# A change to a kernel

A Trainium2 kernel in Tile for eight cores. Each change is traced through the code before it is run; then its result is given, and at the end why.

## The inputs

From the reference program:

~~~python
D_MODEL = 1024
BATCH = 1
SEQ = 256
DEPTH = 1
CHUNK = 64
Q_BLOCK = 128
POOL_WINDOWS = (2, 4, 8, 16)
N_POOL_GROUPS = len(POOL_WINDOWS)
POOL_WIDTH = D_MODEL // 2
POOL_GROUP = POOL_WIDTH // N_POOL_GROUPS
N_HEADS = 4
HEAD_DIM = D_MODEL // 16
V_HEAD_DIM = 2 * HEAD_DIM
QK_WIDTH = N_HEADS * 2 * HEAD_DIM
ATTN_WIDTH = N_HEADS * V_HEAD_DIM
ROT_DIM = HEAD_DIM // 4
ROPE_THETA = 500000.0
N_BRANCHES = 2
IN_WIDTH = POOL_WIDTH + 2 * QK_WIDTH + ATTN_WIDTH + N_BRANCHES * D_MODEL
N_EXPERTS = 32
TOP_K = 4
D_EXPERT = D_MODEL
SWIGLU_LIMIT = 7.0
SWIGLU_ALPHA = 1.702
NORM_EPS = 1e-6
kernel_name = "hybrid_pool_diffattn_moe_block"
_drawn_inputs = setup_float32
def setup_float32(seed: int = 0) -> dict:
    key = jax.random.key(0)
    ks = jax.random.split(key, 26)
    f32 = jnp.float32
    nrm = lambda k, shape, sc: jax.random.normal(k, shape, f32) * sc
    L, D, E, F = DEPTH, D_MODEL, N_EXPERTS, D_EXPERT
    return {
        "x": nrm(ks[0], (BATCH, SEQ, D), 1.0),
        "mix_norm_g": 1.0 + nrm(ks[1], (L, D), 0.05),
        "w_in": nrm(ks[2], (L, D, IN_WIDTH), D ** -0.5),
        "b_branch_gate": nrm(ks[3], (L, N_BRANCHES * D), 0.02),
        "pool_w": nrm(ks[4], (L, N_POOL_GROUPS, POOL_GROUP, POOL_GROUP), POOL_GROUP ** -0.5),
        "pool_scale": 1.0 + nrm(ks[5], (L, POOL_WIDTH), 0.1),
        "pool_up": nrm(ks[6], (L, POOL_WIDTH, D), POOL_WIDTH ** -0.5),
        "q_norm_g": 1.0 + nrm(ks[7], (L, HEAD_DIM), 0.05),
        "k_norm_g": 1.0 + nrm(ks[8], (L, HEAD_DIM), 0.05),
        "lambda_q1": nrm(ks[9], (L, HEAD_DIM), 0.1),
        "lambda_k1": nrm(ks[10], (L, HEAD_DIM), 0.1),
        "lambda_q2": nrm(ks[11], (L, HEAD_DIM), 0.1),
        "lambda_k2": nrm(ks[12], (L, HEAD_DIM), 0.1),
        "subln_g": 1.0 + nrm(ks[13], (L, V_HEAD_DIM), 0.05),
        "attn_up": nrm(ks[14], (L, ATTN_WIDTH, D), ATTN_WIDTH ** -0.5),
        "w_out": nrm(ks[15], (L, D, D), D ** -0.5),
        "ffn_norm_g": 1.0 + nrm(ks[16], (L, D), 0.05),
        "router_w": nrm(ks[17], (L, D, E), D ** -0.5),
        "router_b": nrm(ks[18], (L, E), 0.01),
        "exp_w_gate": nrm(ks[19], (L, E, D, F), D ** -0.5),
        "exp_b_gate": nrm(ks[20], (L, E, F), 0.02),
        "exp_w_up": nrm(ks[21], (L, E, D, F), D ** -0.5),
        "exp_b_up": nrm(ks[22], (L, E, F), 0.02),
        "exp_w_down": nrm(ks[23], (L, E, F, D), F ** -0.5),
        "exp_b_down": nrm(ks[24], (L, E, D), 0.02),
    }
def setup_float32(seed=0):
    import zlib
    import numpy as np
    out = dict(_drawn_inputs(seed))
    spreads = {}
    factors = {'b_branch_gate': 3.16,
     'lambda_k1': 5.419,
     'exp_b_gate': 7.054,
     'exp_b_up': 8.0,
     'exp_b_down': 6.691}
    for name, (base, spread) in spreads.items():
        noise = np.random.default_rng([zlib.crc32(name.encode()), seed]).standard_normal(out[name].shape)
        drawn = base * np.exp(spread * noise) if base else spread * noise
        out[name] = __import__('jax').numpy.asarray(drawn.astype(out[name].dtype))
    for name, factor in factors.items():
        out[name] = (out[name] * factor).astype(out[name].dtype)
    return out
def setup_inputs():
    return {k: jnp.asarray(v).astype(jnp.bfloat16) for k, v in setup_float32(0).items()}
~~~

## The kernel

This version passes the check below. Parts that the changes do not touch are left out, as marked.

~~~python
import numpy as np
import ml_dtypes
import concourse.bass as bass
from concourse import mybir
BF = mybir.dt.bfloat16
F32 = mybir.dt.float32
ALU = mybir.AluOpType
ACTF = mybir.ActivationFunctionType
AX = mybir.AxisListType
ALL8 = ("core_a", "core_b", "hbm")
NE = 4
CAP = 64
THR = 64
EPS = 1e-6
DEPTH = 1 << 20
BLOCKS = ((0, 512), (512, 768), (768, 1024))
def input_shard_spec():
    return {
        "w_out": (None, ALL8[:2], None),
        "pool_up": (None, None, ALL8[:2]),
        "attn_up": (None, None, ALL8[:2]),
        "exp_w_gate": (None, ALL8, None, None),
        "exp_b_gate": (None, ALL8, None),
        "exp_w_up": (None, ALL8, None, None),
        "exp_b_up": (None, ALL8, None),
        "exp_w_down": (None, ALL8, None, None),
        "exp_b_down": (None, ALL8, None),
    }
def _tables():
    bf = ml_dtypes.bfloat16
    core = np.zeros((8, 128, 352), np.float32)
    tok = np.arange(256)
    for c in range(8):
# ... lines 34 to 38 left out
        core[c, :, 0:256] = a.reshape(2, 128, 128).transpose(1, 0, 2).reshape(128, 256)
        core[c, :, 256 + half] = 1.0
        for j in range(8):
            core[c, j, 258 + j] = 1.0
        for k in range(2):
            core[c, 8 + 8 * half + 2 * (c // 2) + k, 266 + k] = 0.5
        core[c, 24 + c // 2, 268] = 1.0
        core[c, :, 269] = c % 4 in (1, 2)
        core[c, :, 270] = c % 4 in (0, 3)
        core[c, :, 271 + c // 4] = 1.0
        core[c, {1: 5, 2: 6}.get(c % 4, 7), 275] = 1.0
        core[c, 2 * half:2 * half + 2, 274] = 1.0
        for h in range(2):
            for i in range(16):
                core[c, 16 * c + i, 288 + 32 * h + 16 * h + i] = 1.0
    com = np.zeros((128, 320), np.float32)
    p = np.arange(128)
# ... lines 56 to 76 left out
def kernel(tc, ins, outs):
# ... lines 78 to 82 left out
    t_m = nc.inline_tensor(m_np, name="t_m")
# ... lines 84 to 87 left out
    with ExitStack() as st:
        cp = st.enter_context(tc.sbuf_pool(name="const", bufs=1))
        rp = st.enter_context(tc.sbuf_pool(name="recv", bufs=1))
        wp = st.enter_context(tc.sbuf_pool(name="wts", bufs=1))
        pp = st.enter_context(tc.psum_pool(name="ps", bufs=1))
        def bank(i, shape, dt=F32, name="pb"):
            return pp.tile(shape, dt, name=f"{name}", tag=f"bank{i}")
        every = rp.tile([128, 8, 128], BF, name="every")
        big = rp.tile([128, 2048], BF, name="big")
        rs1 = rp.tile([128, 2, 1024], BF, name="rs1")
        H2 = rp.tile([128, 2, 1024], BF, name="H2")
        comb4 = rp.tile([128, 2, 4], F32, name="comb4")
        blocks = BLOCKS
        rs2 = [big[:, 0:1024].rearrange("p (h c) -> p h c", h=2)]
        outg = [big[:, 1024:2048].rearrange("p (h c) -> p h c", h=2)]
        rcv = big[:].rearrange("p (r h d) -> p r h d", r=8, h=2)
        rs2 += [rp.tile([128, 2, hi - lo], BF, name=f"rs2_{lo}")[:] for lo, hi in blocks[1:]]
        outg += [rp.tile([128, 2, hi - lo], BF, name=f"outg_{lo}")[:] for lo, hi in blocks[1:]]
        cc = st.enter_context(tc.collective(
            replica_groups=gp, sems=5 + 2 * len(BLOCKS),
            shared_outs=[every[:], big[:], rs1[:], H2[:], comb4[:], *rs2[1:], *outg[1:]]))
        S_Q, S_O, S_R1, S_H, S_C = cc.sems[:5]
        sems2 = [(cc.sems[5 + 2 * b], cc.sems[6 + 2 * b]) for b in range(len(blocks))]
        half_c = cp.tile([128, 8], F32, name="half_c")
        nc.vector.memset(half_c[:], -0.5)
        epsc = cp.tile([128, 1], F32, name="epsc")
        nc.vector.memset(epsc[:], EPS)
        tl = cp.tile([128, 1], F32, name="tl")
        nc.scalar.activation(tl[:], epsc[:], ACTF.Sqrt)
        xt = cp.tile([128, 2, 1024], BF, name="xt", tag="A4", bufs=1)
        xr = ins["x"][0].rearrange("(h p) d -> p h d", p=128)
        for h in range(2):
            nc.sync.dma_start(out=xt[:, h, :], in_=xr[:, h, :])
        com = cp.tile([128, 320], BF, name="com")
        nc.scalar.dma_start(out=com[:], in_=t_com[:, :])
        core = cp.tile([128, 352], BF, name="core")
        nc.sync.dma_start(out=core[:], in_=t_core[bass.ds(pid, 1), :, :].rearrange("o p f -> p (o f)"))
        rows = cp.tile([28, 128], BF, name="rows")
        nc.scalar.dma_start(out=rows[0:8, :], in_=ins["mix_norm_g"][0].rearrange("(a p) -> a p", p=128))
        nc.scalar.dma_start(out=rows[8:24, :], in_=ins["b_branch_gate"][0].rearrange("(a p) -> a p", p=128))
        nc.scalar.dma_start(out=rows[24:28, :], in_=ins["pool_scale"][0].rearrange("(a p) -> a p", p=128))
        rowb = cp.tile([8, 128], BF, name="rowb")
        nc.vector.memset(rowb[:], 0.0)
        ident = com[:, 0:128]
        Lst = com[:, 128:256]
        ones = cp.tile([128, 128], BF, name="ones")
        nc.vector.memset(ones[:], 1.0)
        onesf = cp.tile([128, 128], F32, name="onesf")
        nc.vector.memset(onesf[:], 1.0)
        ebias = cp.tile([128, 2, NE, 128], BF, name="ebias")
        bd = cp.tile([128, 1024], BF, name="bd")
# ... lines 139 to 141 left out
        wx = cp.tile([128, 8, 256], BF, name="wx", tag="q4", bufs=3)
        nc.sync.dma_start(out=wx[:], in_=w_in[:, :, bass.ds((pid % 4) * 512 + (pid // 4) * 256, 256)])
        wg = cp.tile([128, 8, 256], BF, name="wg", tag="q4", bufs=3)
        nc.sync.dma_start(out=wg[:], in_=w_in[:, :, bass.ds((pid % 2) * 1024 + (pid // 2) * 256 + 2048, 256)])
        cf = cp.tile([128, 208], F32, name="cf")
        nc.gpsimd.dma_start(out=cf[:], in_=t_f[:, :])
        iota = cf[:, 64:128]
        msk = cp.tile([4, 512], BF, name="msk")
        nc.gpsimd.dma_start(out=msk[:], in_=t_m[:, :])
        nc.gpsimd.dma_start(out=rowb[5:6, 0:64], in_=ins["q_norm_g"][:, :])
        nc.gpsimd.dma_start(out=rowb[6:7, 0:64], in_=ins["k_norm_g"][:, :])
        nc.gpsimd.dma_start(out=rowb[7:8, 0:64], in_=t_m[0:1, 0:64])
        nc.gpsimd.dma_start(out=rowb[0:1, :], in_=ins["subln_g"][:, :])
        for i, n in enumerate(("lambda_q1", "lambda_k1", "lambda_q2", "lambda_k2")):
            nc.gpsimd.dma_start(out=rowb[1 + i:2 + i, 0:64], in_=ins[n][:, :])
        pw = cp.tile([128, 128], BF, name="pw")
        nc.sync.dma_start(out=pw[:], in_=ins["pool_w"][0, bass.ds(pid // 2, 1)].rearrange("o c d -> c (o d)"))
        up = cp.tile([128, 4, 256], BF, name="up")
        pid_p = nc.gpsimd.partition_id()
        with tc.If(pid_p % 2 == 0) as branch:
            nc.gpsimd.dma_start(out=up[:], in_=ins["pool_up"][0].rearrange("(g p) c -> p g c", p=128))
        with branch.Else():
            nc.gpsimd.dma_start(out=up[:], in_=ins["attn_up"][0].rearrange("(g p) c -> p g c", p=128))
        wo = cp.tile([128, 2, 1024], BF, name="wo", tag="q4", bufs=3)
        nc.sync.dma_start(out=wo[:], in_=ins["w_out"][0].rearrange("(k p) d -> p k d", p=128))
        rw = cp.tile([128, 4, 2, 32], BF, name="rw")
        nc.sync.dma_start(out=rw[:].rearrange("p c j e -> p c (j e)"),
                          in_=ins["router_w"][0].rearrange("(c i j) e -> i c (j e)", c=4, j=2))
        wtiles = {}
        wlast = {}
        dmas = []
        def load(key, shape, src):
            t = wp.tile(shape, BF, name="w_%s_%d_%d_%d" % key, tag="w", bufs=56)
            d = nc.sync.dma_start(out=t[:], in_=src)
            dmas.append((d.ins, shape[1] * shape[2] * 256))
            total = 0
            for prev, size in reversed(dmas):
                total += size
                if total > DEPTH:
                    tc.add_manual_dep(d.ins, prev.name, mybir.DependencyInfo(
                        mybir.DependencyClass.Sync, mybir.DependencyReason.DATA), reason="weight queue depth")
                    break
            wtiles[key] = t
        for e in range(NE):
# ... lines 186 to 193 left out
            else:
                for b, (lo, hi) in enumerate(blocks):
                    cuts = range(0, 9, 1024 // (hi - lo))
                    for f0, f1 in zip(cuts, cuts[1:]):
                        key = ("d", e, f0, 1000 + lo)
                        load(key, [128, f1 - f0, hi - lo], src[:, f0:f1, lo:hi])
                        for f in range(f0, f1):
                            wlast[lo, f] = wtiles[key][:, f - f0, :]
        def wdown(e, f, lo):
            if e < NE - 1:
                return wtiles["d", e, f, 0][:, 0, :], 0
            return wlast[lo, f], lo
        junk = cp.tile([128, 1024], BF, name="junk")
        ss1 = cp.tile([128, 2], F32, name="ss1")
        r1 = cp.tile([128, 2], F32, name="r1")
        def rsqrt_of(dst, ss, n, scale):
            nc.vector.tensor_scalar(dst, ss, scale, EPS, ALU.mult, ALU.add)
            return nc.gpsimd.tensor_tensor(dst, dst, half_c[0:dst.shape[0], 0:n], ALU.pow)
        colsT = cp.tile([128, 11], F32, name="colsT")
        pc = bank(6, [128, 11], name="pc")
        nc.tensor.matmul(pc[:], rows[:], core[0:28, 258:269], start=True, stop=True)
        nc.vector.tensor_copy(colsT[:], pc[:])
        half_f = cp.tile([128, 8], F32, name="half_f")
        nc.vector.tensor_copy(half_f[:, 0:2], core[:, 256:258])
        nc.vector.tensor_copy(half_f[:, 2:8], core[:, 269:275])
        hT = [cp.tile([128, 2, 256], BF, name=f"hT{i}", tag=f"hx{i}", bufs=1) for i in range(4)]
        for a in range(8):
            pt = bank(a % 4, [128, 256], BF, name=f"pt{a}")
            for h in range(2):
                ht = nc.tensor.transpose(pt[:, 128 * h:128 * h + 128], xt[:, h, 128 * a:128 * a + 128], ident)
            if a % 2 == 0:
                hd = nc.vector.tensor_scalar(hT[a // 2][:, a % 2, :], pt[:], colsT[:, a:a + 1], None, ALU.mult)
            else:
                hs = nc.scalar.activation(hT[a // 2][:, a % 2, :], pt[:], ACTF.Copy, scale=colsT[:, a:a + 1])
        def after(d, e):
            tc.add_manual_dep(d.ins, e.ins.name, mybir.DependencyInfo(
                mybir.DependencyClass.NoSync, mybir.DependencyReason.DATA), reason="order")
            return d
        def after_h(d):
            return after(d, hd)
        def warm(n, d, b=7):
            pd = bank(b, [128, 256], name="pd")
            for _ in range(n):
                after(nc.tensor.matmul(pd[:], ones[:], com[:, 0:256], start=True, stop=True), d)
        colsB = cp.tile([128, 8], F32, name="colsB")
        pcb = bank(5, [128, 8], BF, name="pcb")
        nc.tensor.transpose(pcb[:], rowb[:], ident[0:8, 0:8])
        nc.vector.tensor_copy(colsB[:], pcb[:])
        lp = cp.tile([64, 2], F32, name="lp")
        nc.vector.tensor_tensor(lp[:], colsB[0:64, 1:5:2], colsB[0:64, 2:5:2], ALU.mult)
        pls = bank(7, [128, 2], name="pls")
        nc.tensor.matmul(pls[:], onesf[0:64, :], lp[:], start=True, stop=True)
        s16 = cp.tile([8, 128], BF, name="s16")
        nc.vector.tensor_copy(s16[:], core[0:8, 275:276].to_broadcast([8, 128]))
        gq = bank(6, [128, 64], name="gq")
        nc.tensor.matmul(gq[:], s16[:], rowb[:, 0:64], start=True, stop=True)
        s0 = cp.tile([8, 128], BF, name="s0")
        nc.vector.tensor_copy(s0[:], ident[0:8, 0:1].to_broadcast([8, 128]))
        pgs = bank(5, [128, 128], name="pgs")
        nc.tensor.matmul(pgs[:], s0[:], rowb[:], start=True, stop=True)
        gsub = cp.tile([128, 128], F32, name="gsub")
        nc.scalar.mul(gsub[:], pgs[:], 0.8)
        cm = cp.tile([128, 2, 24], F32, name="cm")
        cf16 = cf[:, 0:32].rearrange("p (h k) -> p h k", h=2)
        nc.vector.tensor_scalar(cm[:, :, 0:8], cf16[:, :, 0:8], half_f[:, 2:3], half_f[:, 3:4], ALU.mult, ALU.add)
        nc.vector.tensor_scalar(cm[:, :, 8:16], cf16[:, :, 8:16], half_f[:, 2:3], None, ALU.mult)
        nc.vector.tensor_scalar(cm[:, :, 16:24], cf[:, 192:208].rearrange("p (h k) -> p h k", h=2), half_f[:, 2:3],
                                None, ALU.mult)
        G = cp.tile([128, 2, 4, 64], F32, name="G", tag="t2", bufs=5)
        SN = cp.tile([128, 2, 4, 16], F32, name="SN")
        gq4 = gq[:].unsqueeze(1).to_broadcast([128, 4, 64])
        for h in range(2):
            after_h(nc.vector.tensor_copy(G[:, h], gq4))
# ... lines 267 to 276 left out
        r1q = cp.tile([128, 2], F32, name="r1q")
        nc.vector.tensor_tensor(r1q[:], r1[:], r1[:], ALU.mult)
        nc.vector.tensor_scalar(r1q[:], r1q[:], 1.0 / 64, None, ALU.mult)
        diag = cp.tile([128, 2, 128], F32, name="diag", tag="diag", bufs=1)
        for h in range(2):
            nc.vector.tensor_scalar(diag[:, h, :], ident, r1[:, h:h + 1], None, ALU.mult)
        r1x = cp.tile([128, 2, 2], F32, name="r1x")
        for j in range(2):
            nc.vector.tensor_scalar(r1x[:, :, j], r1[:], half_f[:, 2 + j:3 + j], None, ALU.mult)
        prj = bank(4, [128, 2, 256], name="prj")
        for a in range(8):
            for h in range(2):
                ht = nc.tensor.matmul(prj[:, h, :], hT[a // 2][:, a % 2, 128 * h:128 * h + 128], wx[:, a, :],
                                      start=a == 0 and h == 0, stop=a == 7, skip_group_check=True)
        isel = cp.tile([128, 2, 128], BF, name="isel")
        for h in range(2):
            nc.vector.tensor_scalar(isel[:, h, :], ident, half_f[:, h:h + 1], None, ALU.mult)
        uind = cp.tile([4, 128], BF, name="uind")
        after_h(nc.vector.tensor_scalar(uind[:], msk[:, 0:128], half_f[0:4, 7:8], None, ALU.mult))
        qT = cp.tile([128, 2, 128], BF, name="qT")
        nc.vector.memset(qT[:], 0.0)
        sq = cp.tile([128, 8, 64], F32, name="sq", tag="t2", bufs=5)
        qk4 = prj[:].rearrange("p h (j d) -> p (h j) d", d=64)
        nc.scalar.activation(sq[:], qk4, ACTF.Square)
        ssq = cp.tile([128, 8], F32, name="ssq")
        qn = cp.tile([128, 8, 64], F32, name="qn", tag="t2", bufs=5)
        qr = cp.tile([128, 8, 64], BF, name="qr", tag="qr", bufs=1)
        rt = cp.tile([128, 8, 16], F32, name="rt")
# ... lines 305 to 319 left out
        snd = cp.tile([128, 2, 2, 2, 2, 128], BF, name="snd", tag="B4", bufs=1)
        qrj = qr[:].rearrange("p (h j m) d -> p j h (m d)", h=2, j=2)
        for g in range(2):
            for i in range(2):
                if i == 0:
                    sv = nc.vector.tensor_scalar(snd[:, g, :, i], qrj, half_f[:, 4 + g:5 + g], None, ALU.mult)
                else:
                    sc = nc.scalar.activation(snd[:, g, :, i], qrj, ACTF.Copy, scale=half_f[:, 4 + g:5 + g])
        cc.remote_dma_broadcast_einops(rcv.rearrange("p r h d -> p r (h d)"),
                                       snd[:].rearrange("p g j i h d -> p (g j i) (h d)"), remote_sem=S_Q,
                                       rearrange="R p S f -> S p R f")
        le = cp.tile([128, 2], F32, name="le")
        after(nc.scalar.activation(le[:], pls[:], ACTF.Exp), sc)
        lam = cp.tile([128, 1], F32, name="lam")
        nc.vector.tensor_scalar(lam[:], le[:, 1:2], le[:, 0:1], -0.2, ALU.subtract, ALU.add)
        prb = bank(5, [128, 256], name="prb")
        nc.tensor.matmul(prb[:], onesf[:], diag[:].rearrange("p h t -> p (h t)"), start=True, stop=True)
        rB = cp.tile([128, 256], F32, name="rB", tag="rB", bufs=1)
        nc.scalar.copy(rB[:], prb[:])
        cc.wait_inc(S_Q, 16, acquire=[big[:]])
        pkT = bank(0, [128, 256], name="pkT")
        pqT = bank(1, [128, 128], name="pqT")
# ... lines 342 to 347 left out
        kT = cp.tile([128, 256], BF, name="kT")
# ... lines 349 to 360 left out
        pT = cp.tile([128, 128], BF, name="pT")
# ... lines 362 to 364 left out
        mine = cp.tile([128, 4, 2, 128], BF, name="mine")
        nc.scalar.activation(mine[:, :, 0, :], pyg[:].unsqueeze(1).to_broadcast([128, 4, 128]), ACTF.Copy, scale=colsT[:, 10:11])
        mx = cp.tile([128, 2], F32, name="mx")
        nc.vector.reduce_max(mx[:], psc[:], AX.X)
        nmx = cp.tile([128, 2], F32, name="nmx")
        nc.vector.tensor_scalar(nmx[:], mx[:], -0.125, None, ALU.mult)
        ex = cp.tile([128, 2, 256], BF, name="ex", tag="t1", bufs=1)
        sm = cp.tile([128, 2], F32, name="sm")
        eT = cp.tile([128, 2, 256], BF, name="eT", tag="qr", bufs=1)
# ... lines 374 to 385 left out
        rs = cp.tile([128, 2], F32, name="rs")
        nc.vector.reciprocal(rs[:], sm[:])
        nc.vector.tensor_tensor(rs[:, 1:2], rs[:, 1:2], lam[:], ALU.mult)
        o1 = cp.tile([128, 128], F32, name="o1")
        nc.vector.tensor_scalar(o1[:], po[:, 0, :], rs[:, 0:1], None, ALU.mult)
        nc.vector.scalar_tensor_tensor(o1[:], po[:, 1, :], rs[:, 1:2], o1[:], ALU.mult, ALU.add)
        so = cp.tile([128, 1], F32, name="so")
        nc.scalar.activation(junk[:, 0:128], o1[:], ACTF.Square, accum_out=so[:])
        rsqrt_of(so[:], so[:], 1, 1.0 / 128)
        ob = cp.tile([128, 128], BF, name="ob")
# ... lines 396 to 403 left out
        rb = cp.tile([1, 32], BF, name="rb")
        after(nc.gpsimd.dma_start(out=rb[:], in_=ins["router_b"][:, :]), pow1)
        g2r = cp.tile([4, 256], BF, name="g2r")
        after(nc.gpsimd.dma_start(out=g2r[:], in_=ins["ffn_norm_g"][0].rearrange("(c f) -> c f", c=4)), pow1)
        after(nc.gpsimd.dma_start(out=ebias[0:8, 0], in_=ins["exp_b_gate"][0].rearrange("e (a p) -> a e p", p=128)), pow1)
        after(nc.gpsimd.dma_start(out=ebias[0:8, 1], in_=ins["exp_b_up"][0].rearrange("e (a p) -> a e p", p=128)), pow1)
        after(nc.gpsimd.dma_start(out=bd[0:NE, :], in_=ins["exp_b_down"][0]), pow1)
        blk = cp.tile([128, 8, 64], BF, name="blk")
        nc.vector.tensor_copy(blk[:], ident[:, 0:8].unsqueeze(2).to_broadcast([128, 8, 64]))
        pg = bank(7, [128, 2, 256], name="pg")
        for s in range(2):
            for a in range(8):
                nc.tensor.matmul(pg[:, s, :], wg[:, a, 128 * s:128 * s + 128], hT[a // 2][:, a % 2, :], start=a == 0, stop=a == 7)
        th = cp.tile([128, 2, 256], F32, name="th", tag="t2", bufs=5)
        after(nc.vector.tensor_tensor(th[:], pg[:], rB[:].unsqueeze(1).to_broadcast([128, 2, 256]), ALU.mult), sv)
        for s in range(2):
            nc.scalar.activation(th[:, s, :], th[:, s, :], ACTF.Tanh, bias=colsT[:, 8 + s:9 + s], scale=0.5)
        py = bank(3, [128, 2, 256], name="py")
        cc.wait_inc(S_O, 16, acquire=[every[:]])
        ev = every[:].rearrange("p r f -> p (r f)")
        mT = cp.tile([128, 2, 256], BF, name="mT")
# ... lines 425 to 429 left out
        part = cp.tile([128, 2, 1024], BF, name="part", tag="B4", bufs=1)
# ... lines 431 to 444 left out
        for first in (True, False):
# ... lines 446 to 451 left out
            if first:
                pg2 = bank(1, [128, 256], name="pg2")
                nc.tensor.matmul(pg2[:], msk[:, 384:512], g2r[:], start=True, stop=True)
                g2b = cp.tile([128, 256], F32, name="g2b", tag="diag", bufs=1)
                after(nc.scalar.copy(g2b[:], pg2[:]), mo)
                sumq = cp.tile([128, 4, 32], F32, name="sumq")
                nc.vector.reduce_sum(sumq[:, 0, :], ident.rearrange("p (j m) -> p m j", j=4), AX.X)
                for j in range(1, 4):
                    nc.vector.tensor_copy(sumq[:, j, :], sumq[:, 0, :])
                cc.wait_inc(S_R1, 16, acquire=[rs1[:]])
        s2 = cp.tile([128, 2], F32, name="s2")
        nc.scalar.activation(junk[:, 0:256], px2[:], ACTF.Square, accum_out=s2[:, 0:1])
        x2 = cp.tile([128, 256], F32, name="x2")
        nc.vector.tensor_copy(x2[:], px2[:])
        ps2 = bank(1, [128, 1], name="ps2")
        nc.tensor.matmul(ps2[:], sumq[:].rearrange("p j m -> p (j m)"), s2[:, 0:1], start=True, stop=True)
        xg = cp.tile([128, 256], F32, name="xg", tag="rB", bufs=1)
        nc.vector.tensor_scalar(s2[:, 1:2], ps2[:], 1.0 / 1024, EPS, ALU.mult, ALU.add)
        nc.gpsimd.tensor_tensor(s2[:, 1:2], s2[:, 1:2], half_c[:, 0:1], ALU.pow)
        nc.vector.tensor_tensor(xg[:], x2[:], g2b[:], ALU.mult)
        h2 = cp.tile([128, 256], BF, name="h2")
        nc.vector.tensor_scalar(h2[:], xg[:], s2[:, 1:2], None, ALU.mult)
        for q in range(4):
            for h in range(2):
                cc.remote_dma_broadcast_einops(H2[:, h, 256 * q:256 * q + 256], h2[32 * q + 16 * h:32 * q + 16 * h + 16, :],
                                               remote_sem=S_H, repeat="R p c -> S (R p) c")
        h2l = cp.tile([128, 256], BF, name="h2l")
        nc.vector.scalar_tensor_tensor(h2l[:], xg[:], s2[:, 1:2], h2[:], ALU.mult, ALU.subtract)
        ph2 = bank(2, [128, 4, 128], BF, name="ph2")
        for j in range(4):
            nc.tensor.transpose(ph2[:, j, :], (h2, h2l)[j // 2][:, j % 2::2], ident)
        h2T = cp.tile([128, 4, 128], BF, name="h2T", tag="t1", bufs=1)
        nc.vector.tensor_copy(h2T[:], ph2[:])
        pl = bank(3, [32, 32], name="pl")
        nc.tensor.matmul(pl[:], ones[0:1, 0:32], rb[:], start=True, stop=False)
        for q in range(4):
            for j in range(4):
# ... lines 489 to 491 left out
        lg = cp.tile([32, 32], F32, name="lg")
        nc.vector.tensor_copy(lg[:], pl[:])
        m8 = cp.tile([32, 8], F32, name="m8")
        nc.vector.max(m8[:], lg[:])
        i8 = cp.tile([32, 8], mybir.dt.uint32, name="i8")
        nc.vector.max_index(i8[:], m8[:], lg[:])
        i4 = cp.tile([32, 4], F32, name="i4")
        nc.vector.tensor_copy(i4[:], i8[:, 0:4])
        nm = cp.tile([32, 1], F32, name="nm")
        nc.vector.tensor_scalar(nm[:], m8[:, 0:1], -1.0, None, ALU.mult)
        e4 = cp.tile([32, 4], F32, name="e4")
        se = cp.tile([32, 1], F32, name="se")
        nc.scalar.activation(e4[:], m8[:, 0:4], ACTF.Exp, bias=nm[:], accum_out=se[:])
        nc.vector.reciprocal(se[:], se[:])
        oh = cp.tile([32, 4, 32], F32, name="oh")
        nc.vector.tensor_tensor(oh[:], cf[0:32, 32:64].unsqueeze(1).to_broadcast([32, 4, 32]),
                                i4[:].unsqueeze(2).to_broadcast([32, 4, 32]), ALU.is_equal)
        nc.vector.tensor_tensor(oh[:], oh[:], e4[:].unsqueeze(2).to_broadcast([32, 4, 32]), ALU.mult)
        cb = cp.tile([32, 32], F32, name="cb")
        nc.vector.reduce_sum(cb[:], oh[:].rearrange("p k e -> p e k"), AX.X)
        nc.vector.tensor_scalar(cb[:], cb[:], se[:], None, ALU.mult)
        for h in range(2):
            cc.remote_dma_broadcast_einops(comb4[:, h, :], cb[16 * h:16 * h + 16, :], remote_sem=S_C,
                                           rearrange="R p (S e) -> S (R p) e")
        cc.wait_inc(S_H, 128, acquire=[H2[:]])
        cc.wait_inc(S_C, 32, acquire=[comb4[:]])
        sel = cp.tile([128, 2, 4], BF, name="sel")
        nc.vector.tensor_scalar(sel[:], comb4[:], 0.0, None, ALU.is_gt)
        ppos = bank(0, [128, 2, 4], name="ppos")
        nc.tensor.matmul(ppos[:, 0, :], Lst, sel[:, 0, :], start=True, stop=True)
        nc.tensor.matmul(ppos[:, 1, :], ones[:], sel[:, 0, :], start=True, stop=False)
        nc.tensor.matmul(ppos[:, 1, :], Lst, sel[:, 1, :], start=False, stop=True)
        pcnt = bank(3, [128, 4], name="pcnt")
        for h in range(2):
            nc.tensor.matmul(pcnt[:], ones[:], sel[:, h, :], start=h == 0, stop=h == 1)
        nover = cp.tile([128, 8], F32, name="nover")
        over = cp.tile([128, 4, 4], F32, name="over")
# ... lines 529 to 532 left out
        nover_i = cp.tile([128, 8], mybir.dt.int32, name="nover_i")
        nc.vector.tensor_copy(nover_i[:, 0:5], nover[:, 0:5])
        slot = cp.tile([128, 8], F32, name="slot")
        nc.vector.scalar_tensor_tensor(slot[:], ppos[:].rearrange("p h e -> p (h e)"), 1.0,
                                       sel[:].rearrange("p h e -> p (h e)"), ALU.add, ALU.mult)
        P = cp.tile([128, 2, 4 * CAP], BF, name="P")
# ... lines 539 to 543 left out
        cw = cp.tile([128, 8], F32, name="cw")
        nc.vector.tensor_scalar(cw[:], comb4[:].rearrange("p h e -> p (h e)"), 0.5, None, ALU.mult)
        Pw = cp.tile([128, 2, 4 * CAP], BF, name="Pw")
        cpad = cp.tile([128, 2, 128], BF, name="cpad")
        nc.vector.memset(cpad[:], 0.0)
        XT = []
        def gather(e):
            px = bank(2 + e, [128, 8, CAP], name=f"pxt{e}")
            x_ = cp.tile([128, 8, CAP], BF, name=f"XT{e}", tag=f"hx{e}", bufs=1)
            for i in range(2):
                for a in range(4 * i, 4 * i + 4):
                    for h in range(2):
                        nc.tensor.matmul(px[:, a, :], H2[:, h, 128 * a:128 * a + 128], P[:, h, CAP * e:CAP * e + CAP],
                                         start=h == 0, stop=h == 1)
                if i == 0:
                    nc.vector.tensor_copy(x_[:, 0:4, :], px[:, 0:4, :])
                else:
                    nc.scalar.copy(x_[:, 4:8, :], px[:, 4:8, :])
            XT.append(x_)
        gather(0)
        gather(1)
        def gate_up(e, bias, wpiece, xs):
# ... lines 566 to 576 left out
            a_ = cp.tile([128, 8, CAP], BF, name="ae", tag="ae", bufs=2)
            swiglu(pg_[:], pu_[:], a_[:].rearrange("p f s -> p (f s)"), 128)
            return a_
        def swiglu(pg_, pu_, dst, n):
            g = cp.tile([n, 512], F32, name="ge", tag="q4", bufs=3)
            nc.vector.tensor_scalar(g[:], pg_, 7.0, None, ALU.min)
            t = cp.tile([n, 512], F32, name="te", tag="q4", bufs=3)
            nc.scalar.activation(t[:], g[:], ACTF.Tanh, scale=0.851)
            u = cp.tile([n, 512], F32, name="ue", tag="q4", bufs=3)
            nc.vector.tensor_scalar(u[:], pu_, 7.0, -7.0, ALU.min, ALU.max)
            nc.vector.scalar_tensor_tensor(t[:], t[:], 1.0, g[:], ALU.add, ALU.mult)
            nc.vector.scalar_tensor_tensor(dst, u[:], 1.0, t[:], ALU.add, ALU.mult)
        part2 = [cp.tile([128, 2, hi - lo], BF, name=f"part2_{lo}", tag=("A4", "hx0", "hx1")[i], bufs=1) for i, (lo, hi) in enumerate(blocks)]
        fin = [cp.tile([128, 256], BF, name=f"fin_{lo}") for lo, hi in blocks]
        orr = out[0].rearrange("(h p) d -> p h d", p=128)
        def overflow():
            total = nc.values_load(nover_i[0:1, 4:5], min_val=0, max_val=16)
            with tc.If(total > 0):
                with tc.For_i(0, NE, 1) as e:
                    rest = cp.tile([128, 2], F32, name="rest")
                    nc.vector.tensor_scalar(rest[:], slot[:].rearrange("p (h e) -> p h e", h=2)[:, :, bass.ds(e, 1)]
                                            .rearrange("p h o -> p (h o)"), float(-THR), None, ALU.add)
                    we = cp.tile([128, 2], F32, name="we")
                    nc.vector.tensor_copy(we[:], cw[:].rearrange("p (h e) -> p h e", h=2)[:, :, bass.ds(e, 1)]
                                          .rearrange("p h o -> p (h o)"))
                    eb = [cp.tile([1, 1024], BF, name=f"eb{j}", tag="t2", bufs=5) for j in range(2)]
# ... lines 603 to 605 left out
                    with tc.For_i(0, n_e, 1):
                        Po = cp.tile([128, 2, CAP], BF, name="Po")
                        Pwo = cp.tile([128, 2, CAP], BF, name="Pwo")
                        for h in range(2):
                            nc.vector.tensor_scalar(Po[:, h, :], cf[:, 128:192], rest[:, h:h + 1], None, ALU.is_equal)
                            nc.vector.tensor_scalar(Pwo[:, h, :], Po[:, h, :], we[:, h:h + 1], None, ALU.mult)
                        nc.vector.tensor_scalar(rest[:], rest[:], float(-CAP), None, ALU.add)
                        pxo = bank(2, [128, 8, CAP], name="pxo")
                        for a in range(8):
                            for h in range(2):
                                nc.tensor.matmul(pxo[:, a, :], H2[:, h, 128 * a:128 * a + 128], Po[:, h, :],
                                                 start=h == 0, stop=h == 1)
                        XO = cp.tile([128, 8, CAP], BF, name="XO", tag="hx0", bufs=1)
                        nc.vector.tensor_copy(XO[:], pxo[:])
                        pto = bank(3, [128, 256], BF, name="pto")
                        for i in range(2):
                            for h in range(2):
                                nc.tensor.transpose(pto[64 * i:64 * i + 64, 128 * h:128 * h + 128], Pwo[:, h, :], ident)
                        PTo = cp.tile([128, 256], BF, name="PTo", tag="qr", bufs=1)
                        nc.vector.tensor_copy(PTo[:], pto[:])
                        def piece(k, q):
                            t = cp.tile([128, 2, 1024], BF, name="wo_piece", tag="A4" if q % 2 == 0 else "B4", bufs=1)
                            nc.gpsimd.dma_start(out=t[:], in_=ins[k][0, bass.ds(e, 1), 256 * q:256 * q + 256, :]
                                                .rearrange("o (a p) f -> p (o a) f", p=128))
                            return t
# ... lines 631 to 642 left out
                        as_ = cp.tile([64, 1024], BF, name="as_", tag="t2", bufs=5)
# ... lines 644 to 648 left out
                        ao = cp.tile([128, 8, CAP], BF, name="ao", tag="ae", bufs=2)
# ... lines 650 to 658 left out
                        yo = cp.tile([128, 1024], BF, name="yo", tag="t2", bufs=5)
# ... lines 660 to 666 left out
        flip = [0]
        def evac(dst, src):
            flip[0] ^= 1
            if flip[0]:
                nc.vector.tensor_copy(dst, src)
            else:
                nc.scalar.copy(dst, src)
        def tables():
# ... lines 675 to 689 left out
            PwT = cp.tile([128, 4, 256], BF, name="PwT")
            for i in range(2):
                nc.vector.tensor_copy(PwT[:, 2 * i:2 * i + 1 + i, :], pwt[i][:, 0:1 + i])
            combT = cp.tile([128, 256], BF, name="combT")
# ... lines 694 to 700 left out
        for e in range(NE):
# ... lines 702 to 710 left out
            y = cp.tile([128, 1024], BF, name="y", tag="t2", bufs=5)
# ... lines 712 to 744 left out
        for b, (blo, bhi) in enumerate(blocks):
            s_r, s_o = sems2[b]
            cc.wait_inc(s_r, 16, acquire=[rs2[b]])
            q0, q1 = blo // 256, bhi // 256
            rows_ = slice(32 * q0, 32 * q1)
            pf = bank(b % 2, [128, 256], name=f"pf{b}")
            for q in range(q0, q1):
                for h in range(2):
                    nc.tensor.matmul(pf[32 * q:32 * q + 32, :], com[:, 256 + 32 * h:288 + 32 * h],
                                     rs2[b][:, h, 256 * q - blo:256 * q - blo + 256], start=h == 0, stop=h == 1,
                                     skip_group_check=True)
            nc.vector.tensor_tensor(fin[b][rows_, :], pf[rows_, :], x2[rows_, :], ALU.add)
            for q in range(q0, q1):
                for h in range(2):
                    cc.remote_dma_broadcast_einops(outg[b][:, h, 256 * q - blo:256 * q - blo + 256],
                                                   fin[b][32 * q + 16 * h:32 * q + 16 * h + 16, :], remote_sem=s_o,
                                                   repeat="R p c -> S (R p) c")
            cc.wait_inc(s_o, 32 * (q1 - q0), acquire=[outg[b]])
            nc.sync.dma_start(out=orr[:, :, blo:bhi], in_=outg[b])
~~~

## The check

Each version is built for the chip and then run in the instruction-level simulator with its race detector on. The run must end, and the outputs must be finite and agree with the reference within bounds. A version can fail by a data race, a semaphore race, a deadlock, NaN or inf, wrong values, a read of memory that it has not written, or a refusal by the build. The simulator fills memory that was never written with NaN and refuses most reads of bytes that still belong to an earlier tile. Tile gives a tile its slot at its first write; tiles of one tag take their slots in the order in which the code first writes them, while other ready work may be reordered; a deadlock over slots is found when the kernel is built.

## Change 1, to the kernel above

~~~diff
--- before.py
+++ after.py
@@ -46,7 +46,7 @@
         core[c, :, 269] = c % 4 in (1, 2)
         core[c, :, 270] = c % 4 in (0, 3)
         core[c, :, 271 + c // 4] = 1.0
-        core[c, {1: 5, 2: 6}.get(c % 4, 7), 275] = 1.0
+        core[c, {1: 0, 2: 1}.get(c % 4, 2), 275] = 1.0
         core[c, 2 * half:2 * half + 2, 274] = 1.0
         for h in range(2):
             for i in range(16):
@@ -95,14 +95,14 @@
         every = rp.tile([128, 8, 128], BF, name="every")
         big = rp.tile([128, 2048], BF, name="big")
         rs1 = rp.tile([128, 2, 1024], BF, name="rs1")
-        H2 = rp.tile([128, 2, 1024], BF, name="H2")
+        H2 = rp.tile([128, 4, 2, 256], BF, name="H2")
         comb4 = rp.tile([128, 2, 4], F32, name="comb4")
         blocks = BLOCKS
         rs2 = [big[:, 0:1024].rearrange("p (h c) -> p h c", h=2)]
-        outg = [big[:, 1024:2048].rearrange("p (h c) -> p h c", h=2)]
+        outg = [big[:, 1024:2048].rearrange("p (g c) -> p g c", c=256)]
         rcv = big[:].rearrange("p (r h d) -> p r h d", r=8, h=2)
         rs2 += [rp.tile([128, 2, hi - lo], BF, name=f"rs2_{lo}")[:] for lo, hi in blocks[1:]]
-        outg += [rp.tile([128, 2, hi - lo], BF, name=f"outg_{lo}")[:] for lo, hi in blocks[1:]]
+        outg += [rp.tile([128, (hi - lo) // 128, 256], BF, name=f"outg_{lo}")[:] for lo, hi in blocks[1:]]
         cc = st.enter_context(tc.collective(
             replica_groups=gp, sems=5 + 2 * len(BLOCKS),
             shared_outs=[every[:], big[:], rs1[:], H2[:], comb4[:], *rs2[1:], *outg[1:]]))
@@ -126,6 +126,7 @@
         nc.scalar.dma_start(out=rows[0:8, :], in_=ins["mix_norm_g"][0].rearrange("(a p) -> a p", p=128))
         nc.scalar.dma_start(out=rows[8:24, :], in_=ins["b_branch_gate"][0].rearrange("(a p) -> a p", p=128))
         nc.scalar.dma_start(out=rows[24:28, :], in_=ins["pool_scale"][0].rearrange("(a p) -> a p", p=128))
+        rowg = cp.tile([3, 64], BF, name="rowg")
         rowb = cp.tile([8, 128], BF, name="rowb")
         nc.vector.memset(rowb[:], 0.0)
         ident = com[:, 0:128]
@@ -148,9 +149,9 @@
         iota = cf[:, 64:128]
         msk = cp.tile([4, 512], BF, name="msk")
         nc.gpsimd.dma_start(out=msk[:], in_=t_m[:, :])
-        nc.gpsimd.dma_start(out=rowb[5:6, 0:64], in_=ins["q_norm_g"][:, :])
-        nc.gpsimd.dma_start(out=rowb[6:7, 0:64], in_=ins["k_norm_g"][:, :])
-        nc.gpsimd.dma_start(out=rowb[7:8, 0:64], in_=t_m[0:1, 0:64])
+        nc.gpsimd.dma_start(out=rowg[0:1, :], in_=ins["q_norm_g"][:, :])
+        nc.gpsimd.dma_start(out=rowg[1:2, :], in_=ins["k_norm_g"][:, :])
+        nc.gpsimd.dma_start(out=rowg[2:3, :], in_=t_m[0:1, 0:64])
         nc.gpsimd.dma_start(out=rowb[0:1, :], in_=ins["subln_g"][:, :])
         for i, n in enumerate(("lambda_q1", "lambda_k1", "lambda_q2", "lambda_k2")):
             nc.gpsimd.dma_start(out=rowb[1 + i:2 + i, 0:64], in_=ins[n][:, :])
@@ -217,14 +218,16 @@
         nc.vector.tensor_copy(half_f[:, 0:2], core[:, 256:258])
         nc.vector.tensor_copy(half_f[:, 2:8], core[:, 269:275])
         hT = [cp.tile([128, 2, 256], BF, name=f"hT{i}", tag=f"hx{i}", bufs=1) for i in range(4)]
+        hG = [wp.tile([128, 1, 1024], BF, name=f"hG{i}", tag="w", bufs=56) for i in range(2)]
+        hG = [t[:, 0, 512 * j:512 * j + 512].rearrange("p (k t) -> p k t", k=2) for t in hG for j in range(2)]
+        gm1 = cp.tile([128, 8], F32, name="gm1")
+        nc.vector.tensor_scalar(gm1[:], colsT[:, 0:8], -1.0, None, ALU.add)
         for a in range(8):
             pt = bank(a % 4, [128, 256], BF, name=f"pt{a}")
             for h in range(2):
                 ht = nc.tensor.transpose(pt[:, 128 * h:128 * h + 128], xt[:, h, 128 * a:128 * a + 128], ident)
-            if a % 2 == 0:
-                hd = nc.vector.tensor_scalar(hT[a // 2][:, a % 2, :], pt[:], colsT[:, a:a + 1], None, ALU.mult)
-            else:
-                hs = nc.scalar.activation(hT[a // 2][:, a % 2, :], pt[:], ACTF.Copy, scale=colsT[:, a:a + 1])
+            hd = nc.vector.tensor_copy(hT[a // 2][:, a % 2, :], pt[:])
+            hs = nc.scalar.activation(hG[a // 2][:, a % 2, :], pt[:], ACTF.Copy, scale=gm1[:, a:a + 1])
         def after(d, e):
             tc.add_manual_dep(d.ins, e.ins.name, mybir.DependencyInfo(
                 mybir.DependencyClass.NoSync, mybir.DependencyReason.DATA), reason="order")
@@ -235,24 +238,10 @@
             pd = bank(b, [128, 256], name="pd")
             for _ in range(n):
                 after(nc.tensor.matmul(pd[:], ones[:], com[:, 0:256], start=True, stop=True), d)
-        colsB = cp.tile([128, 8], F32, name="colsB")
-        pcb = bank(5, [128, 8], BF, name="pcb")
-        nc.tensor.transpose(pcb[:], rowb[:], ident[0:8, 0:8])
-        nc.vector.tensor_copy(colsB[:], pcb[:])
-        lp = cp.tile([64, 2], F32, name="lp")
-        nc.vector.tensor_tensor(lp[:], colsB[0:64, 1:5:2], colsB[0:64, 2:5:2], ALU.mult)
-        pls = bank(7, [128, 2], name="pls")
-        nc.tensor.matmul(pls[:], onesf[0:64, :], lp[:], start=True, stop=True)
-        s16 = cp.tile([8, 128], BF, name="s16")
-        nc.vector.tensor_copy(s16[:], core[0:8, 275:276].to_broadcast([8, 128]))
+        s3 = cp.tile([3, 128], BF, name="s3")
+        nc.vector.tensor_copy(s3[:], core[0:3, 275:276].to_broadcast([3, 128]))
         gq = bank(6, [128, 64], name="gq")
-        nc.tensor.matmul(gq[:], s16[:], rowb[:, 0:64], start=True, stop=True)
-        s0 = cp.tile([8, 128], BF, name="s0")
-        nc.vector.tensor_copy(s0[:], ident[0:8, 0:1].to_broadcast([8, 128]))
-        pgs = bank(5, [128, 128], name="pgs")
-        nc.tensor.matmul(pgs[:], s0[:], rowb[:], start=True, stop=True)
-        gsub = cp.tile([128, 128], F32, name="gsub")
-        nc.scalar.mul(gsub[:], pgs[:], 0.8)
+        nc.tensor.matmul(gq[:], s3[:], rowg[:], start=True, stop=True)
         cm = cp.tile([128, 2, 24], F32, name="cm")
         cf16 = cf[:, 0:32].rearrange("p (h k) -> p h k", h=2)
         nc.vector.tensor_scalar(cm[:, :, 0:8], cf16[:, :, 0:8], half_f[:, 2:3], half_f[:, 3:4], ALU.mult, ALU.add)
@@ -284,10 +273,11 @@
         for j in range(2):
             nc.vector.tensor_scalar(r1x[:, :, j], r1[:], half_f[:, 2 + j:3 + j], None, ALU.mult)
         prj = bank(4, [128, 2, 256], name="prj")
-        for a in range(8):
-            for h in range(2):
-                ht = nc.tensor.matmul(prj[:, h, :], hT[a // 2][:, a % 2, 128 * h:128 * h + 128], wx[:, a, :],
-                                      start=a == 0 and h == 0, stop=a == 7, skip_group_check=True)
+        for i, src in enumerate((hT, hG)):
+            for a in range(8):
+                for h in range(2):
+                    ht = nc.tensor.matmul(prj[:, h, :], src[a // 2][:, a % 2, 128 * h:128 * h + 128], wx[:, a, :],
+                                          start=i + a + h == 0, stop=i == 1 and a == 7, skip_group_check=True)
         isel = cp.tile([128, 2, 128], BF, name="isel")
         for h in range(2):
             nc.vector.tensor_scalar(isel[:, h, :], ident, half_f[:, h:h + 1], None, ALU.mult)
@@ -328,6 +318,20 @@
         cc.remote_dma_broadcast_einops(rcv.rearrange("p r h d -> p r (h d)"),
                                        snd[:].rearrange("p g j i h d -> p (g j i) (h d)"), remote_sem=S_Q,
                                        rearrange="R p S f -> S p R f")
+        colsB = cp.tile([128, 8], F32, name="colsB")
+        pcb = bank(5, [128, 8], BF, name="pcb")
+        after(nc.tensor.transpose(pcb[:], rowb[:], ident[0:8, 0:8]), ht)
+        after(nc.vector.tensor_copy(colsB[:], pcb[:]), sv)
+        lp = cp.tile([64, 2], F32, name="lp")
+        nc.vector.tensor_tensor(lp[:], colsB[0:64, 1:5:2], colsB[0:64, 2:5:2], ALU.mult)
+        pls = bank(6, [128, 2], name="pls")
+        nc.tensor.matmul(pls[:], onesf[0:64, :], lp[:], start=True, stop=True)
+        s0 = cp.tile([8, 128], BF, name="s0")
+        nc.vector.tensor_copy(s0[:], ident[0:8, 0:1].to_broadcast([8, 128]))
+        pgs = bank(5, [128, 128], name="pgs")
+        after(nc.tensor.matmul(pgs[:], s0[:], rowb[:], start=True, stop=True), ht)
+        gsub = cp.tile([128, 128], F32, name="gsub")
+        after(nc.scalar.mul(gsub[:], pgs[:], 0.8), sc)
         le = cp.tile([128, 2], F32, name="le")
         after(nc.scalar.activation(le[:], pls[:], ACTF.Exp), sc)
         lam = cp.tile([128, 1], F32, name="lam")
@@ -412,8 +416,10 @@
         nc.vector.tensor_copy(blk[:], ident[:, 0:8].unsqueeze(2).to_broadcast([128, 8, 64]))
         pg = bank(7, [128, 2, 256], name="pg")
         for s in range(2):
-            for a in range(8):
-                nc.tensor.matmul(pg[:, s, :], wg[:, a, 128 * s:128 * s + 128], hT[a // 2][:, a % 2, :], start=a == 0, stop=a == 7)
+            for i, src in enumerate((hT, hG)):
+                for a in range(8):
+                    after(nc.tensor.matmul(pg[:, s, :], wg[:, a, 128 * s:128 * s + 128], src[a // 2][:, a % 2, :],
+                                           start=i + a == 0, stop=i == 1 and a == 7), ht)
         th = cp.tile([128, 2, 256], F32, name="th", tag="t2", bufs=5)
         after(nc.vector.tensor_tensor(th[:], pg[:], rB[:].unsqueeze(1).to_broadcast([128, 2, 256]), ALU.mult), sv)
         for s in range(2):
@@ -471,10 +477,8 @@
         nc.vector.tensor_tensor(xg[:], x2[:], g2b[:], ALU.mult)
         h2 = cp.tile([128, 256], BF, name="h2")
         nc.vector.tensor_scalar(h2[:], xg[:], s2[:, 1:2], None, ALU.mult)
-        for q in range(4):
-            for h in range(2):
-                cc.remote_dma_broadcast_einops(H2[:, h, 256 * q:256 * q + 256], h2[32 * q + 16 * h:32 * q + 16 * h + 16, :],
-                                               remote_sem=S_H, repeat="R p c -> S (R p) c")
+        cc.remote_dma_broadcast_einops(H2[:].rearrange("p q h c -> p (q h) c"), h2[:], remote_sem=S_H,
+                                       repeat="R (g p) c -> S (R p) g c", sizes={"p": 16})
         h2l = cp.tile([128, 256], BF, name="h2l")
         nc.vector.scalar_tensor_tensor(h2l[:], xg[:], s2[:, 1:2], h2[:], ALU.mult, ALU.subtract)
         ph2 = bank(2, [128, 4, 128], BF, name="ph2")
@@ -510,11 +514,10 @@
         cb = cp.tile([32, 32], F32, name="cb")
         nc.vector.reduce_sum(cb[:], oh[:].rearrange("p k e -> p e k"), AX.X)
         nc.vector.tensor_scalar(cb[:], cb[:], se[:], None, ALU.mult)
-        for h in range(2):
-            cc.remote_dma_broadcast_einops(comb4[:, h, :], cb[16 * h:16 * h + 16, :], remote_sem=S_C,
-                                           rearrange="R p (S e) -> S (R p) e")
-        cc.wait_inc(S_H, 128, acquire=[H2[:]])
-        cc.wait_inc(S_C, 32, acquire=[comb4[:]])
+        cc.remote_dma_broadcast_einops(comb4[:], cb[:], remote_sem=S_C, rearrange="R (h p) (S e) -> S (R p) h e",
+                                       sizes={"p": 16, "e": 4})
+        cc.wait_inc(S_H, 16, acquire=[H2[:]])
+        cc.wait_inc(S_C, 16, acquire=[comb4[:]])
         sel = cp.tile([128, 2, 4], BF, name="sel")
         nc.vector.tensor_scalar(sel[:], comb4[:], 0.0, None, ALU.is_gt)
         ppos = bank(0, [128, 2, 4], name="ppos")
@@ -553,7 +556,7 @@
             for i in range(2):
                 for a in range(4 * i, 4 * i + 4):
                     for h in range(2):
-                        nc.tensor.matmul(px[:, a, :], H2[:, h, 128 * a:128 * a + 128], P[:, h, CAP * e:CAP * e + CAP],
+                        nc.tensor.matmul(px[:, a, :], H2[:, a // 2, h, 128 * (a % 2):128 * (a % 2) + 128], P[:, h, CAP * e:CAP * e + CAP],
                                          start=h == 0, stop=h == 1)
                 if i == 0:
                     nc.vector.tensor_copy(x_[:, 0:4, :], px[:, 0:4, :])
@@ -613,7 +616,7 @@
                         pxo = bank(2, [128, 8, CAP], name="pxo")
                         for a in range(8):
                             for h in range(2):
-                                nc.tensor.matmul(pxo[:, a, :], H2[:, h, 128 * a:128 * a + 128], Po[:, h, :],
+                                nc.tensor.matmul(pxo[:, a, :], H2[:, a // 2, h, 128 * (a % 2):128 * (a % 2) + 128], Po[:, h, :],
                                                  start=h == 0, stop=h == 1)
                         XO = cp.tile([128, 8, CAP], BF, name="XO", tag="hx0", bufs=1)
                         nc.vector.tensor_copy(XO[:], pxo[:])
@@ -754,10 +757,8 @@
                                      rs2[b][:, h, 256 * q - blo:256 * q - blo + 256], start=h == 0, stop=h == 1,
                                      skip_group_check=True)
             nc.vector.tensor_tensor(fin[b][rows_, :], pf[rows_, :], x2[rows_, :], ALU.add)
-            for q in range(q0, q1):
-                for h in range(2):
-                    cc.remote_dma_broadcast_einops(outg[b][:, h, 256 * q - blo:256 * q - blo + 256],
-                                                   fin[b][32 * q + 16 * h:32 * q + 16 * h + 16, :], remote_sem=s_o,
-                                                   repeat="R p c -> S (R p) c")
-            cc.wait_inc(s_o, 32 * (q1 - q0), acquire=[outg[b]])
-            nc.sync.dma_start(out=orr[:, :, blo:bhi], in_=outg[b])
+            cc.remote_dma_broadcast_einops(outg[b], fin[b][rows_, :], remote_sem=s_o, repeat="R (g p) c -> S (R p) g c", sizes={"p": 16})
+            cc.wait_inc(s_o, 16, acquire=[outg[b]])
+            for h in range(2):
+                nc.sync.dma_start(out=orr[:, h, blo:bhi].rearrange("p (q c) -> p q c", c=256),
+                                  in_=outg[b].rearrange("p (q h) c -> p q h c", h=2)[:, :, h, :])
~~~

### Trace

1. Hunks in order.
 - `core` column 275: the one moves from rows 5/6/7 to rows 0/1/2.
 - `H2` becomes `[128, 4, 2, 256]`; `outg` becomes groups of 256 columns.
 - `rowg` `[3, 64]` is new and takes three gpsimd loads that went to `rowb` rows 5..7.
 - `hG`: two tiles of pool `wp`, tag `w`, bufs 56, plus `gm1`; `hT` is now a plain copy.
 - The `colsB`/`pls`/`gsub` block moves after the S_Q send; `pls` goes from bank 7 to bank 6; `s16` becomes `s3`.
 - `prj` (bank 4) and `pg` (bank 7) accumulate over `hT` and `hG`.
 - One S_H send replaces eight (128 to 16); one S_C send replaces two (32 to 16); one s_o send per block replaces 2·(q1-q0).
 - `gather` and `pxo` index the new `H2`; the output is stored by two DMAs per block.

2. Selector. `s3` reads `core[0:3, 275:276]`, with its one at row 0 for c%4 = 1, row 1 for c%4 = 2, row 2 otherwise. `rowg` rows 0, 1, 2 hold q_norm_g, k_norm_g and the `t_m` row, matching the old 5, 6, 7. All 3×64 elements are written by the three DMAs, and the matmul contracts 3 partitions on both operands. Nothing unwritten is read. Only rows 0..4 of `rowb` are used by `s0` (row 0) and `colsB` columns 1..4; the other rows stay at the memset zero.

3. Algebra of the split. `hT` = x transposed, `hG` = (g-1)·x transposed; the `prj` sum is g·x·w as before. `start=i + a + h == 0` is true only at the first matmul of bank 4. For h=1 the first write has start false. The Trainium skill says that `first_mm` clears the bits of the whole 2 KiB bank over the written quadrants, so the first h=1 write overwrites and later ones add. In `pg`, `start=i + a == 0` occurs at s=0 and s=1; the s=0 group has finished its 16 matmuls before s=1 starts, so the cleared bits lose no pending sum. The values hold.

4. `hG` shapes: each tile is `[128, 1, 1024]`; `t[:, 0, 512*j:512*j+512]` viewed as (2, 256) gives four views, `hG[0..3]`. For a=0 the write is `hG[0][:, 0, :]`, a=3 gives `hG[1][:, 1, :]`, a=7 gives `hG[3][:, 1, :]`. All eight pieces are written before `prj` reads them. Indices are sound.

5. When does tag `w` give these two tiles their slots? The tag's other writers are in `load`: `t = wp.tile(shape, BF, ..., tag="w", bufs=56)` followed by `nc.sync.dma_start(out=t[:], in_=src)`. The load loop `for e in range(NE)` is above `hG` in the code, and so are its first writes. The `hG` first writes are the activations in `for a in range(8)`, after the loop. Tiles of one tag are first written in code order, so both `hG` tiles come behind every weight tile.

6. How many weight tiles are ahead? Lines 186 to 193 are left out, so the count is bounded from printed facts. `wdown` reads `wtiles["d", e, f, 0][:, 0, :]` for e = 0..2, f = 0..7: 24 down pieces of 1024 columns, 2 KiB per partition each. For e = 3 the printed branch makes, for (0, 512), `range(0,9,2)` = 4 tiles of `[128,2,512]`; for (512, 768), `range(0,9,4)` = 2 tiles of `[128,4,256]`; for (768, 1024) 2 more; again 2 KiB each. That is 32 down tiles. Gate and up are 4 experts × 2 matrices × 1024×1024 bf16, 2 MiB each: 16 KiB per partition per matrix, 128 KiB in all. With 2 KiB pieces that is 64 tiles, 96 together.

7. Could larger gate/up pieces keep the count at 56 or less? All weights are 64 + 128 = 192 KiB per partition. Slots are sized to the largest tile; 56 slots of 4 KiB would be 224 KiB, above the about 208 KiB usable that the Trainium skill gives. At 2 KiB they take 112 KiB. Holding all gate/up in the remaining 24 tiles needs over 5 KiB each, 56×5.3 KiB, about 299 KiB, impossible. Reuse of slots is therefore forced if gate/up pass through this tag, as the names `wtiles` and `wpiece` and the single loader indicate. With 2 KiB pieces, tile 57 waits for tile 1 to be released.

8. Follow the wait. Tile 1 belongs to expert 0 and is released by its readers, the expert matmuls. Those run on `XT`, made by `gather(0)` from `H2` and `P`. `H2` arrives after `cc.wait_inc(S_H, 16, ...)`, whose send reads `h2`, from `x2`, from the reduced `rs1`, from `mT`, which comes after the gates `th` = f(`pg`), and from the attention, which comes from `qr`, from `prj`. `prj` and `pg` read `hG`. So `hG` needs a slot in tag `w`, turn 97; turn 57 needs expert 0; expert 0 needs `prj`; `prj` needs `hG`. The chain closes on itself.

9. Does anything break the cycle? With 56 slots, the first 56 loads fill all of them, and the later loads hold the turn. `hG` on ScalarE is ready early, yet code order within the tag keeps it behind tiles 57..96. Even if it could go first, no slot of the first 56 would be free. The manual dependency `weight queue depth` only makes loads wait for earlier loads and frees no slot. No printed line takes `hG` before the loads. The cycle is complete on every schedule.

10. PSUM moves. `pls` in bank 6 follows `gq`, whose readers include the `G` copies; `pcb`, `pgs`, `prb` follow each other in bank 5 with `colsB` and `gsub` as the readers. `ht` is the last `prj` matmul by then, `sv` and `sc` are set in the preceding loop; each `after` names an earlier instruction. No backward edge is found there.

11. Sends. `H2` group g = 2q+h equals source partition block 32q+16h, so `(g p)` matches `(q h)`; `128 * (a % 2)` inside `a // 2` gives column 128a. For a=7: q=3, columns 128..255. One send earns 16, as S_Q's single send does with its 16, while eight earned 128. `comb4`: (h p) and (S e) give the old placement, 16. `outg` for block 0 has 4 groups in 1024 columns, rows 0..127; block 1 rows 64..95 give 2 groups into `[128, 2, 256]`. The stores pick h from `(q h)`, shapes `[128, q, 256]` on both sides. These agree.

12. Weighing: selector, algebra, sends and stores hold. The certain fault is the slot cycle in tag `w`, which arises before any simulated instruction matters. The forecast is a deadlock found when the kernel is built, resting on more than 56 weight tiles preceding `hG`.

Verdict before the run: it deadlocks (chance of passing: 6 in 100).

### Result

The version deadlocked.

~~~text
concourse.bass_interp.DeadlockException: Deadlock detected!
Tile pt4_408 (needed by I-409, InstMatmult from kernel.py::228) is waiting for a slot of tag 'bank0' of pool 'ps' (bufs=1); all of that tag's slots are held by pt0_388.
Tile pt5_413 (needed by I-414, InstMatmult from kernel.py::228) is waiting for a slot of tag 'bank1' of pool 'ps' (bufs=1); all of that tag's slots are held by pt1_393.
Tile pt6_418 (needed by I-419, InstMatmult from kernel.py::228) is waiting for a slot of tag 'bank2' of pool 'ps' (bufs=1); all of that tag's slots are held by pt2_398.
Tile pt7_423 (needed by I-424, InstMatmult from kernel.py::228) is waiting for a slot of tag 'bank3' of pool 'ps' (bufs=1); all of that tag's slots are held by pt3_403.
Tile w_exp_w_up_2_0_0_290 (needed by I-291, InstDMACopy from kernel.py::176) is waiting for a slot of tag 'w' of pool 'wts' (bufs=56); all of that tag's slots are held by w_d_0_0_0_210, w_d_0_1_0_212, w_d_0_2_0_214, w_d_0_3_0_216, w_d_0_4_0_218, w_d_0_5_0_220, w_d_0_6_0_222, w_d_0_7_0_224, w_d_1_0_0_258, w_d_1_1_0_260, w_d_1_2_0_262, w_d_1_3_0_264, w_d_1_4_0_266, w_d_1_5_0_268, w_d_1_6_0_270, w_d_1_7_0_272, w_exp_w_gate_0_0_0_178, w_exp_w_gate_0_1_0_180, w_exp_w_gate_0_2_0_182, w_exp_w_gate_0_3_0_184, w_exp_w_gate_0_4_0_186, w_exp_w_gate_0_5_0_188, w_exp_w_gate_0_6_0_190, w_exp_w_gate_0_7_0_19 [cut]
If the tiles on a line above must be live at the same time, raise bufs= for their tag or give some of them another tag.
Core 0, ins I-293, InstDMACopy from kernel.py::176 deadlocked waiting for instruction I-291, InstDMACopy from kernel.py::176 to start in instruction I-293
Core 0, ins I-295, InstDMACopy from kernel.py::176 deadlocked waiting for instruction I-293, InstDMACopy from kernel.py::176 to start in instruction I-295
Core 0, ins I-305, InstDMACopy from kernel.py::176 deadlocked waiting for instruction I-297, InstDMACopy from kernels/t
~~~

## Trying a fix

Steps 5, 8 and 9 found this fault: tag 'w' (bufs=56) is full, tile w_exp_w_up_2_0_0_290 waits, and `hG` queues behind it, so pt4_408 cannot get 'bank0' from pt0_388. `hG` must take its slots before the loads; this adds no SBUF space. The holder list is cut.

~~~diff
--- before.py
+++ after.py
@@ -169,4 +169,7 @@
         nc.sync.dma_start(out=rw[:].rearrange("p c j e -> p c (j e)"),
                           in_=ins["router_w"][0].rearrange("(c i j) e -> i c (j e)", c=4, j=2))
+        hG = [wp.tile([128, 1, 1024], BF, name=f"hG{i}", tag="w", bufs=56) for i in range(2)]
+        for t in hG:
+            nc.vector.memset(t[:, 0, 0:1], 0.0)
         wtiles = {}
         wlast = {}
@@ -219,5 +222,4 @@
         nc.vector.tensor_copy(half_f[:, 2:8], core[:, 269:275])
         hT = [cp.tile([128, 2, 256], BF, name=f"hT{i}", tag=f"hx{i}", bufs=1) for i in range(4)]
-        hG = [wp.tile([128, 1, 1024], BF, name=f"hG{i}", tag="w", bufs=56) for i in range(2)]
         hG = [t[:, 0, 512 * j:512 * j + 512].rearrange("p (k t) -> p k t", k=2) for t in hG for j in range(2)]
         gm1 = cp.tile([128, 8], F32, name="gm1")
~~~

A one-column memset before `load` gives both `hG` tiles the first two slots; the activations then overwrite all 1024 columns. Loads 55 and 56 wait for the `pg` matmuls, which read no expert weight, so the cycle is open and bufs stays 56. The build stopped before simulating, so the merged sends, whose sources split partitions as `(g p)` and `(h p)`, and the moved bank 5 and 6 tiles remain untested. These are the larger risk. Chance of passing: 77 in 100.

The patched version passed the check.

The run confirms that `hG` can take its slots first and that the merged sends and the moved bank tiles pass the check; it was not run on a chip. The patch cures the fault. The added memset is only an early first write, and `bufs=56` stays. It gives up two slots of early weight loading until the `pg` matmuls end. Tiles for `hG` in pool `cp` would avoid that at 4 KiB more per partition, if that much is free, which no run here shows.

## Why change 1 failed

The deciding rule is from the check's description: a tile gets its slot at its first write, and tiles of one tag are first written in code order. Nothing later in a tag can pass a tile that still waits. In the printed lines before the change only the weight tiles used tag "w", and every tile that `prj` read lay outside it, in `cp`, so a weight load could wait without holding up the work that frees its slot.

On a chip. The build stops while the instructions are being ordered, so no program exists and nothing reaches a chip.

The trace in hindsight. Steps 5 to 8 decided it: tag order, 96 weight tiles and a cycle through `prj`. The tile numbers in the message fit the 2 KiB pieces that steps 6 and 7 inferred past the left-out lines, up to the 57th tile; the later pieces are not printed.

Step 9's "Even if it could go first, no slot of the first 56 would be free" holds only where the first 56 loads already have their slots: going first in the tag, `hG` takes two of the 56 slots itself and leaves 54 for weights, as in the patched version.

Step 8 named `prj` as where the cycle closes; the message shows the stall already at `pt4`, because `pt0` to `pt3` stay held. Step 11 is false in "rows 0..127": block 0 is columns 0 to 512, so `rows_` is `slice(0, 64)`, and its 4 groups of 16 are rows 0..63. The slip does not touch the verdict. The patched version keeps the selector, PSUM and send lines.

To carry over. When a tile is moved into a shared tag, count the tiles of that tag whose first write comes earlier in the code; if they and the new tile together exceed `bufs`, check whether enough slots can be freed without the new tile having been written.
